# A change to a kernel

A Trainium2 kernel in Tile for eight cores. Each change is traced through the code before it is run; then its result is given, and at the end why.

## The inputs

From the reference program:

~~~python
D_MODEL = 1024
BATCH = 1
SEQ = 512
DEPTH = 2
CTX_LEN = 256
GRID_W = 64
HEAD_DIM = 64
D_MIX = D_MODEL
NA_HEADS = D_MIX // (4 * HEAD_DIM)
NA_WIDTH = NA_HEADS * HEAD_DIM
CONV_CH = D_MIX // 4
WA_HEADS = D_MIX // (2 * HEAD_DIM)
WA_KV_HEADS = WA_HEADS // 4
WA_QW = WA_HEADS * HEAD_DIM
WA_KVW = WA_KV_HEADS * HEAD_DIM
NA_WIN_ROWS = 8
NA_WIN_COLS = 16
CONV_WIDTH = 3
WA_WINDOW = 128
WA_BLOCK = 128
FFN_DIM = 4 * D_MODEL
ROPE_BASE = 10000.0
EPS = 1e-6
NEG_INF = -1e30
IN_SPLITS = (NA_WIDTH, NA_WIDTH, NA_WIDTH, CONV_CH, CONV_CH, CONV_CH, WA_QW, WA_KVW, WA_KVW)
IN_OFF = tuple(int(v) for v in np.cumsum((0,) + IN_SPLITS))
IN_WIDTH = IN_OFF[-1]
kernel_name = "hymba_natten_shortconv_swa_prefix_dit"
_drawn_inputs = setup_float32
def setup_float32(seed: int = 0) -> dict:
    key = jax.random.key(0)
    ks = jax.random.split(key, 21)
    f32 = jnp.float32
    def nrm(k, shape, s):
        return jax.random.normal(k, shape, f32) * s
    return {
        "x": nrm(ks[0], (BATCH, SEQ, D_MODEL), 1.0),
        "c": nrm(ks[1], (BATCH, D_MODEL), 1.0),
        "ctx": nrm(ks[2], (BATCH, CTX_LEN, D_MODEL), 1.0),
        "c_ctx": nrm(ks[3], (D_MODEL,), 1.0),
        "w_mod": nrm(ks[4], (DEPTH, D_MODEL, 6 * D_MODEL), 0.5 * D_MODEL ** -0.5),
        "b_mod": nrm(ks[5], (DEPTH, 6 * D_MODEL), 0.02),
        "g_norm1": 1.0 + nrm(ks[6], (DEPTH, D_MODEL), 0.02),
        "g_norm2": 1.0 + nrm(ks[7], (DEPTH, D_MODEL), 0.02),
        "w_in": nrm(ks[8], (DEPTH, D_MODEL, IN_WIDTH), D_MODEL ** -0.5),
        "na_q_gain": 1.0 + nrm(ks[9], (DEPTH, HEAD_DIM), 0.02),
        "na_k_gain": 1.0 + nrm(ks[10], (DEPTH, HEAD_DIM), 0.02),
        "na_rpb": nrm(ks[11], (DEPTH, NA_HEADS, 2 * NA_WIN_ROWS - 1, 2 * NA_WIN_COLS - 1), 0.1),
        "conv_w": nrm(ks[12], (DEPTH, CONV_WIDTH, CONV_CH), CONV_WIDTH ** -0.5),
        "conv_bias": nrm(ks[13], (DEPTH, CONV_CH), 0.02),
        "wa_q_gain": 1.0 + nrm(ks[14], (DEPTH, HEAD_DIM), 0.02),
        "wa_k_gain": 1.0 + nrm(ks[15], (DEPTH, HEAD_DIM), 0.02),
        "wa_sink": nrm(ks[16], (DEPTH, WA_HEADS), 0.5),
        "g_out": 1.0 + nrm(ks[17], (DEPTH, D_MIX), 0.02),
        "w_o": nrm(ks[18], (DEPTH, D_MIX, D_MODEL), D_MIX ** -0.5),
        "w_fc1": nrm(ks[19], (DEPTH, D_MODEL, FFN_DIM), D_MODEL ** -0.5),
        "w_fc2": nrm(ks[20], (DEPTH, FFN_DIM, D_MODEL), FFN_DIM ** -0.5),
    }
def setup_float32(seed=0):
    import zlib
    import numpy as np
    out = dict(_drawn_inputs(seed))
    spreads = {}
    factors = {'g_norm1': 6.416,
     'g_norm2': 4.627,
     'na_q_gain': 8.0,
     'na_k_gain': 8.0,
     'na_rpb': 8.0,
     'conv_bias': 64.0,
     'wa_q_gain': 8.0,
     'wa_k_gain': 8.0,
     'wa_sink': 8.0,
     'g_out': 6.621}
    for name, (base, spread) in spreads.items():
        noise = np.random.default_rng([zlib.crc32(name.encode()), seed]).standard_normal(out[name].shape)
        drawn = base * np.exp(spread * noise) if base else spread * noise
        out[name] = __import__('jax').numpy.asarray(drawn.astype(out[name].dtype))
    for name, factor in factors.items():
        out[name] = (out[name] * factor).astype(out[name].dtype)
    return out
def setup_inputs():
    return {k: jnp.asarray(v).astype(jnp.bfloat16) for k, v in setup_float32(0).items()}
~~~

## The kernel

This version passes the check below. Parts that the changes do not touch are left out, as marked.

~~~python
import numpy as np
import ml_dtypes
import concourse.bass as bass
from concourse import mybir
A = mybir.AluOpType
AF = mybir.ActivationFunctionType
# ... lines 7 to 12 stand in the diff
EPS = 1e-6
NEG = -1e30
T0 = 32
def input_shard_spec():
    return {
        "x": (None, None, ALL),
        "ctx": (None, None, ALL),
        "g_norm1": (None, ALL),
        "g_norm2": (None, ALL),
        "na_rpb": (None, J4, None, None),
        "conv_w": (None, None, J4),
        "conv_bias": (None, J4),
        "wa_sink": (None, J4),
        "w_o": (None, None, ALL),
# ... lines 27 to 29 left out
def _tables():
    d = np.arange(64)
    inv = 10000.0 ** (-(np.arange(16) / 16.0))
# ... lines 33 to 58 left out
    cs = np.clip(c - 8, 0, 48)
    ok = (c[None] >= cs[:, None]) & (c[None] < cs[:, None] + 16)
    nm = np.where(ok, 0.0, NEG).astype(np.float32)
    nm = np.concatenate([nm, nm])
    eh = np.zeros((31, 128), np.float32)
    eh[np.arange(31), 78 - np.arange(31)] = 1.0
    sel = np.zeros((2, 24, 2, 128), np.float32)
    for p in range(2):
        for r in range(p, 8, 2):
            sel[p, 3 * r, 0, :] = 1.0 / 512
            sel[p, 3 * r + 1, 1, 64:] = 1.0 / 256
            sel[p, 3 * r + 2, 1, :64] = 1.0 / 256
    ind = np.zeros((128, 2, 3), np.float32)
    ind[:, 0, 0] = 1.0
    ind[64:, 1, 1] = 1.0
    ind[:64, 1, 2] = 1.0
    return rope, sq, wm, nm, eh, sel, ind
def kernel(tc, ins, outs):
    nc = tc.nc
    out = outs[0]
# ... lines 79 to 91 stand in the diff
    j_s, p_s, g_s = pid_s // 2, pid_s % 2, pid_s // 4
    p_t = nc.tensor.snap(pid_t % 2)
    t128 = nc.tensor.snap(p_t * 128)
    t256 = nc.tensor.snap(p_t * 256)
    from contextlib import ExitStack
    with ExitStack() as es:
        W = es.enter_context(tc.sbuf_pool(name="weights", bufs=1))
        C = es.enter_context(tc.sbuf_pool(name="consts", bufs=1))
        K = es.enter_context(tc.sbuf_pool(name="keep", bufs=1))
        T = es.enter_context(tc.sbuf_pool(name="tmp", bufs=2))
        PS = es.enter_context(tc.psum_pool(name="ps", bufs=1))
        def b1(name="b1"):
            return PS.tile([128, 512], F32, name=name, tag="b1", bufs=4)
        def b2(name="b2"):
# ... lines 106 to 122 stand in the diff
        load_mod(0, 1)
        load_mod(0, 0)
        adma(out=v1[16:28], in_=ins["b_mod"].rearrange("l (m c) -> (l m) c", m=6)[:, bass.ds(pid_a * 128, 128)])
        adma(out=v1[28:30], in_=ins["g_norm1"][:, :])
        adma(out=v1[30:32], in_=ins["g_norm2"][:, :])
        win = [W.tile([128, 8, 10, 64], BF, name=f"win{l}") for l in range(2)]
        wo = [W.tile([128, 4, 2, 128], BF, name=f"wo{l}") for l in range(2)]
        w1 = [W.tile([128, 8, 512], BF, name=f"w1{l}") for l in range(2)]
        w2 = [W.tile([128, 4, 1024], BF, name=f"w2{l}") for l in range(2)]
        def load_win(l):
            src = ins["w_in"][l].rearrange("(k p) c -> p k c", p=128)
            for b in (1, 2, 0, 3, 4, 5):
                dma(out=win[l][:, :, (7, 1, 2, 9, 6, 8)[b]], in_=src[:, :, bass.ds(j_s * 64 + 256 * b, 64)])
                if b == 1:
                    dma(out=win[l][:, :, 0], in_=src[:, :, bass.ds(g_s * 64 + 2048, 64)])
                if b == 2:
                    dma(out=win[l][:, :, 3], in_=src[:, :, bass.ds(g_s * 64 + 2176, 64)])
                    dma(out=win[l][:, :, 4:6].rearrange("p k a c -> p k (a c)"), in_=src[:, :, bass.ds(j_s * 128 + 1536, 128)])
        def load_wo(l):
            s = ins["w_o"][l]
            dma(out=wo[l][:, :, 0], in_=s[512:1024].rearrange("(j p) c -> p j c", p=128))
            dma(out=wo[l][64:128, :, 1], in_=s[0:256].rearrange("(j p) c -> p j c", p=64))
            dma(out=wo[l][0:64, :, 1], in_=s[256:512].rearrange("(j p) c -> p j c", p=64))
        def load_ffn(l):
# ... lines 147 to 184 stand in the diff
            load_mod(1, m)
# ... lines 186 to 201 stand in the diff
        nc.vector.memset(zmask[:], 0.0)
        xT = [K.tile([128, 256], F32, name=f"xT{c}") for c in range(3)]
        for c in range(3):
            pt = PS.tile([128, 512], F32, name="b1", tag="b1", bufs=4)
            ptb = pt[:].bitcast(BF)
# ... lines 207 to 242 stand in the diff
        nc.tensor.transpose(pvb[:, 0:32], v1[:], identb[0:32, 0:32])
        vT1 = C.tile([128, 32], F32, name="vT1")
        nc.vector.tensor_copy(vT1[:], pvb[:, 0:32])
        cm = C.tile([128, 16], F32, name="cm")
        nc.vector.tensor_scalar(cm[:], vT1[:, 0:16], -80.0, None, A.max)
        nc.scalar.activation(cm[:], cm[:], AF.Exp, scale=-1.0)
        nc.vector.tensor_scalar(cm[:], cm[:], 1.0, None, A.add)
        nc.vector.reciprocal(cm[:], cm[:])
        silu = C.tile([128, 8, 2], HF, name="silu")
        nc.vector.tensor_tensor(silu[:].rearrange("p k c -> p c k"), cm[:].rearrange("p (c k) -> p c k", c=2),
                                vT1[:, 0:16].rearrange("p (c k) -> p c k", c=2), A.mult)
        mod = [C.tile([128, 6, 2], F32, name=f"mod{l}") for l in range(2)]
        amp = [C.tile([128, 2, 2], F32, name=f"amp{l}") for l in range(2)]
        def modulate(l, ms_):
            ps = b1()
            for m in ms_:
                for k in range(8):
                    nc.tensor.matmul(ps[:, 2 * m:2 * m + 2], lhsT=wmod[l][:, k, m], rhs=silu[:, k], start=(k == 0), stop=(k == 7))
            lo, hi = min(ms_), max(ms_) + 1
            nc.vector.tensor_tensor(mod[l][:, lo:hi], ps[:, 2 * lo:2 * hi].rearrange("p (m c) -> p m c", c=2),
                                    vT1[:, 16 + 6 * l + lo:16 + 6 * l + hi].unsqueeze(2).to_broadcast([128, hi - lo, 2]), A.add)
            for n in range(2):
                if 3 * n + 1 in ms_:
# ... lines 266 to 279 stand in the diff
        for l in range(1):
            nc.gpsimd.memset(hc[l][:, :, T0 - 1:T0], 0.0)
            nc.gpsimd.memset(hc[l][:, :, T0 + 256:T0 + 257], 0.0)
# ... lines 283 to 294 stand in the diff
        vT2 = C.tile([128, 18], F32, name="vT2")
# ... lines 296 to 327 stand in the diff
        vx = [K.tile([128, 4, 128], HF, name=f"vx{l}") for l in range(2)]
        def blk(l, k, t):
            return win[l][:, k, 2 * t:2 * t + 2].rearrange("p a c -> p (a c)")
        def proj(l, t, rhs_of, n):
            ps = b1()
            for k in range(8):
                nc.tensor.matmul(ps[:, 0:n], lhsT=blk(l, k, t), rhs=rhs_of(k), start=(k == 0), stop=(k == 7))
            return ps
        def head_norm(ps, n, p0=0):
            rows = slice(p0, 128)
            sq = T.tile([128, 256], BF, name="sqh")
            nc.scalar.activation(sq[rows, 0:n], ps[rows, 0:n], AF.Square)
            pm = b1()
            nc.tensor.matmul(pm[rows, 0:n], lhsT=hmean[rows, p0:128], rhs=sq[rows, 0:n], start=True, stop=True)
            r = T.tile([128, 256], F32, name="rs_h")
            nc.scalar.activation(r[rows, 0:n], pm[rows, 0:n], AF.Ln, bias=eps_t[rows])
            nc.scalar.activation(r[rows, 0:n], r[rows, 0:n], AF.Exp, scale=-0.5)
            return r
        def scaled(dst, ps, gain, r, n, p0=0):
            nc.vector.scalar_tensor_tensor(dst, ps[p0:128, 0:n], gain, r[p0:128, 0:n], A.mult, A.mult)
        def rope(ps, r, gain, tab, dsts):
            qn = T.tile([128, 256], HF, name="qn")
# ... lines 350 to 358 left out
        def kv(l, c):
            h, base = (hc[l], T0) if c == 0 else (hx[l], T0 + 256 * (c - 1))
            ps = proj(l, 0, lambda k: h[:, k, base:base + 256], 256)
            r = head_norm(ps, 256)
            gain = vT2[:, 6 + l:7 + l]
            if c == 0:
                scaled(kTc[l][:], ps, gain, r, 256)
            else:
                rope(ps, r, gain, rk[:, :, 256 * (c - 1):256 * c], [(kTx[l][:, 256 * (c - 1):256 * c], 0, 128)])
            pv_ = b1()
            for t in range(2):
                for k in range(8):
                    nc.tensor.matmul(pv_[:, 128 * t:128 * t + 128], lhsT=h[:, k, base + 128 * t:base + 128 * t + 128], rhs=blk(l, k, 1), start=(k == 0), stop=(k == 7))
            dst = vc[l][:, 0:2] if c == 0 else vx[l][:, 2 * (c - 1):2 * c]
            nc.scalar.copy(dst, pv_[:, 0:256].rearrange("p (t c) -> p t c", t=2))
        def qconv(l, is_x):
            if is_x:
                n, h, off = 256, hx[l], t256
            else:
                n, h, off = 128, hc[l], t128
            qw = T.tile([64, 2, 256], HF, name="qw")
            ps = proj(l, 2, lambda k: h[:, k, bass.ds(off + T0, n)], n)
            r = head_norm(ps, n)
            gain = vT2[:, 4 + l:5 + l]
            if is_x:
                rope(ps, r, gain, rq, [(qw[:, 0, :], 0, 64), (qw[:, 1, :], 64, 64)])
            else:
                for hh in range(2):
                    s = slice(64 * hh, 64 * hh + 64)
# ... lines 388 to 394 stand in the diff
            hi = slice(0, 64)
            nc.scalar.copy(cx[hi, 0:n + 2], ps5[64:128, 0:n + 2])
            u = T.tile([128, 258], F32, name="cu", bufs=1)
            nc.vector.tensor_tensor(u[hi, 0:n + 2], ps5[hi, 0:n + 2], cx[hi, 0:n + 2], A.mult)
            y = T.tile([128, 256], F32, name="cy", bufs=1)
            cw = lambda t: vT2[hi, 10 + 3 * l + t:11 + 3 * l + t]
            nc.vector.tensor_scalar(y[hi, 0:n], u[hi, 0:n], cw(0), vT2[hi, 16 + l:17 + l], A.mult, A.add)
            for t in (1, 2):
                nc.vector.scalar_tensor_tensor(y[hi, 0:n], u[hi, t:t + n], cw(t), y[hi, 0:n], A.mult, A.add)
# ... lines 404 to 409 stand in the diff
            nc.vector.tensor_tensor_reduce(out=ms[:, 0:nk], in0=S[:, 0:nk], in1=mask, scale=1.0,
                                           scalar=sink_ap if sink_ap is not None else -3.0e38, op0=A.add, op1=A.max, accum_out=m[:])
            n = nk
            if sink_ap is not None:
                nc.vector.tensor_copy(ms[:, nk:nk + 1], sink_ap)
                n = nk + 1
            nm_ = T.tile([128, 1], F32, name="negm", bufs=4)
            nc.vector.tensor_scalar(nm_[:], m[:], -1.0, None, A.mult)
            P = T.tile([128, 776], HF, name="P", tag="P", bufs=2)
            s = T.tile([128, 1], F32, name="ssum", bufs=4)
            nc.scalar.activation(P[:, 0:n], ms[:, 0:n], AF.Exp, bias=nm_[:], accum_out=s[:])
            rc = T.tile([128, 1], F32, name="rcp", bufs=4)
            nc.vector.reciprocal(rc[:], s[:])
            nc.vector.tensor_scalar(P[:, 0:nk], P[:, 0:nk], rc[:], None, A.mult)
            pt = b1("pt")
            ptb = pt[:].bitcast(HF)
            for kt in range(nk // 128):
                nc.tensor.transpose(ptb[:, 128 * kt:128 * kt + 128], P[:, 128 * kt:128 * kt + 128], ident)
            return ptb[:, 0:nk].rearrange("p (k q) -> p k q", q=128)
        def attention(l, is_x, qw, qn, o2):
            ni = 2 if is_x else 1
# ... lines 431 to 437 stand in the diff
                S = b2()
                lq = qn[nr, 128 * i:128 * i + 128]
                nc.tensor.matmul(S[:, 0:256], lhsT=lq, rhs=kTc[l][nr, :], start=True, stop=True)
                if is_x:
                    nc.tensor.matmul(S[:, 256:512], lhsT=lq, rhs=kTx[l][nr, 0:256], start=True, stop=True)
                    nc.tensor.matmul(S[:, 512:768], lhsT=lq, rhs=kTx[l][nr, 256:512], start=True, stop=True)
                pt = softmax_block(S, 128 * kN, nbias[:, l, i, 0:128 * kN], None, "n")
                nc.vector.tensor_copy(ptn[:, 0:kN, 128 * i:128 * i + 128], pt)
            for h in range(2):
                for i in range(ni):
                    S = b2()
                    lq = qw[:, h, 128 * i:128 * i + 128]
                    nc.tensor.matmul(S[:, 0:256], lhsT=lq, rhs=kTc[l][wr, :], start=True, stop=True)
                    if is_x:
                        nc.tensor.matmul(S[:, 256:512], lhsT=lq, rhs=kTx[l][wr, bass.ds(t128, 256)], start=True, stop=True)
                        nc.tensor.matmul(S[:, 512:640], lhsT=lq, rhs=kTx[l][wr, bass.ds(t128 + 256, 128)], start=True, stop=True)
                    pt = softmax_block(S, 128 * kW, wm[:, i, 0:128 * kW], sink[:, 2 * l + h:2 * l + h + 1], "w")
                    nc.scalar.copy(ptw[:, 0:kW, h, 128 * i:128 * i + 128], pt)
            po = b1("po")
            for kt in range(kN):
                lv = vc[l][:, kt, 0:64] if kt < 2 else vx[l][:, kt - 2, 0:64]
                nc.tensor.matmul(po[64:128, 0:nq], lhsT=lv, rhs=ptn[:, kt, 0:nq], start=(kt == 0), stop=(kt == kN - 1))
            nc.vector.tensor_copy(o2[64:128, 0:nq], po[64:128, 0:nq])
            pw = b1("pw")
            pwv = pw[0:64, 0:2 * nq].rearrange("p (h q) -> p h q", h=2)
            for kt in range(kW):
                if kt < 2:
                    lv = vc[l][:, kt, 64:128]
                else:
                    lv = vx[l][:, bass.ds(p_t + (kt - 2), 1), 64:128].rearrange("p o c -> p (o c)")
                nc.tensor.matmul(pwv, lhsT=lv, rhs=ptw[:, kt, :, 0:nq], start=(kt == 0), stop=(kt == kW - 1))
            o1 = T.tile([128, 256], F32, name="o1")
# ... lines 470 to 477 stand in the diff
            nc.scalar.activation(sq[:, 0, 0:n], o1[:, 0:n], AF.Square)
            nc.scalar.activation(sq[:, 1, 0:n], o2[:, 0:n], AF.Square)
# ... lines 480 to 489 stand in the diff
                nc.tensor.matmul(pm[:, t * n:t * n + n], lhsT=sel[:, t], rhs=sg[:], start=True, stop=True)
            r = T.tile([128, 512], F32, name="rs_o", bufs=1)
            nc.scalar.activation(r[:, 0:2 * n], pm[:, 0:2 * n], AF.Ln, bias=eps_t[:])
            nc.scalar.activation(r[:, 0:2 * n], r[:, 0:2 * n], AF.Exp, scale=-0.5)
# ... lines 494 to 500 stand in the diff
            if c == 0:
# ... lines 502 to 508 stand in the diff
                    for t in range(2):
                        nc.tensor.matmul(ps[:, 0:256], lhsT=wo[l][:, j, t], rhs=ox[l][:, 2 * j + c - 1, 256 * t:256 * t + 256],
# ... lines 511 to 534 stand in the diff
                for m in range(4):
                    for k in range(4):
                        nc.tensor.matmul(ps[:, 256 * m:256 * m + 256], lhsT=w2[l][:, k, 512 * hf + 128 * m:512 * hf + 128 * m + 128], rhs=hm[:, k], start=(k == 0), stop=(k == 3))
                    if m % 2 == 1:
                        d = y[:, 4 * hf + m - 1:4 * hf + m + 1].rearrange("p a b -> p (a b)")
                        s_ = ps[:, 256 * (m - 1):256 * (m + 1)]
                        if m == 1:
# ... lines 542 to 591 stand in the diff
            ffn_out(1, c)
            xb = T.tile([128, 256], BF, name="xb")
            nc.vector.tensor_copy(xb[:], xT[c][:])
            pt = b1("pt")
            ptb = pt[:].bitcast(BF)
            for t in range(2):
                nc.tensor.transpose(ptb[:, 128 * t:128 * t + 128], xb[:, 128 * t:128 * t + 128], identb)
            xt = T.tile([128, 2, 128], BF, name="xt")
            nc.vector.tensor_copy(xt[:].rearrange("p t c -> p (t c)"), ptb[:, 0:256])
            fin = K.tile([128, 2, 8, 128], BF, name="fin", tag="ya", bufs=2)
            gather(fin[:], xt[:], "R p t c -> S p t R c")
            dma(out=out[0, 256 * (c - 1):256 * c].rearrange("(t p) c -> p t c", p=128), in_=fin[:].rearrange("p t r c -> p t (r c)"))
~~~

## The check

Each version is built for the chip and then run in the instruction-level simulator with its race detector on. The run must end, and the outputs must be finite and agree with the reference within bounds. A version can fail by a data race, a semaphore race, a deadlock, NaN or inf, wrong values, a read of memory that it has not written, or a refusal by the build. The simulator fills memory that was never written with NaN and refuses most reads of bytes that still belong to an earlier tile. Tile gives a tile its slot at its first write; tiles of one tag take their slots in the order in which the code first writes them, while other ready work may be reordered; a deadlock over slots is found when the kernel is built. The race detector takes semaphore waits and drains, with what follows from them, as order. Queue order serves between TensorE's matmuls and transposes, except in the row-tile case below; on another engine it does not order a compute instruction's write after an earlier compute instruction's read, whatever the distance. It also counts as data races, when nothing orders them, two engines on one PSUM bank and 32-partition quadrant, reads included; two matmuls from different row tiles of one tiling mode into one bank and quadrant; and two Pool instructions in which different Q7 cores both read or both write the same 16 partitions, the cores being counted from each operand's start partition. A wait on an engine's compute instruction covers its earlier compute instructions. Most reads of SBUF or PSUM bytes last written under another tensor's name are refused, padding included.

## Change 1, to the kernel above

~~~diff
--- before.py
+++ after.py
@@ -7,6 +7,7 @@
 BF = mybir.dt.bfloat16
 F32 = mybir.dt.float32
 HF = mybir.dt.float16
+FR = mybir.dt.float32r
 ALL = ("core_a", "core_b", "hbm")
 J4 = ("core_a", "core_b")
 GROUPS = [list(range(8))]
@@ -79,13 +80,18 @@
     rope_np, sq_np, wm_np, nm_np, eh_np, sel_np, ind_np = _tables()
     bf = lambda a: np.ascontiguousarray(a).astype(ml_dtypes.bfloat16)
     hf = lambda a: np.ascontiguousarray(a).astype(np.float16)
-    sq_d = nc.inline_tensor(hf(sq_np), "c_sq")
+    cn = np.zeros((128, 584), np.uint16)
+    cn[:, 0:384] = hf(sq_np.reshape(128, 384)).view(np.uint16)
+    cn[:, 384:390] = bf(ind_np.reshape(128, 6)).view(np.uint16)
+    cn[:, 390:454] = bf(nm_np).view(np.uint16)
+    cn[0:31, 454:582] = bf(eh_np).view(np.uint16)
+    off = np.zeros((128, 2), np.float32)
+    off[0, 1] = off[1, 0] = -30000.0
+    cn[:, 582:584] = bf(off).view(np.uint16)
+    cn_d = nc.inline_tensor(cn.view(ml_dtypes.bfloat16), "c_small")
     rope_d = nc.inline_tensor(hf(rope_np), "c_rope")
     wm_d = nc.inline_tensor(bf(wm_np), "c_wm")
-    nm_d = nc.inline_tensor(bf(nm_np), "c_nm")
-    eh_d = nc.inline_tensor(bf(eh_np), "c_eh")
     sel_d = nc.inline_tensor(np.ascontiguousarray(sel_np), "c_sel")
-    ind_d = nc.inline_tensor(bf(ind_np), "c_ind")
     pid_s = nc.sync.partition_id()
     pid_a = nc.scalar.partition_id()
     pid_t = nc.tensor.partition_id()
@@ -106,17 +112,21 @@
             return PS.tile([128, 1024], F32, name=name, tag="b2", bufs=2)
         dma = nc.sync.dma_start
         nc.scalar.preload_act_table_set("natural_log_exp_and_others")
-        sqc = C.tile([128, 3, 128], HF, name="sqc")
+        cs = C.tile([128, 584], BF, name="cs")
         xin = T.tile([128, 6, 128], BF, name="xin", tag="P", bufs=2)
         v1 = C.tile([32, 128], BF, name="v1")
         v2 = C.tile([18, 128], BF, name="v2")
         nc.gpsimd.memset(v2[:], 0.0)
+        adma = nc.scalar.dma_start
         dma(out=xin[:, 2:6], in_=ins["x"][0].rearrange("(t p) c -> p t c", p=128))
         dma(out=xin[:, 0:2], in_=ins["ctx"][0].rearrange("(t p) c -> p t c", p=128))
-        adma = nc.scalar.dma_start
+        adma(out=cs[:], in_=cn_d[:, :])
         adma(out=v1[0:8], in_=ins["c"].rearrange("o (k p) -> (o k) p", p=128))
         adma(out=v1[8:16], in_=ins["c_ctx"].rearrange("(k p) -> k p", p=128))
-        adma(out=sqc[:], in_=sq_d[:, :, :])
+        sqc = cs[:, 0:384].bitcast(HF).rearrange("p (a c) -> p a c", a=3)
+        ind = cs[:, 384:390].rearrange("p (a c) -> p a c", a=2)
+        nm = cs[:, 390:454]
+        eh = cs[0:31, 454:582]
         wmod = [W.tile([128, 8, 6, 128], BF, name="wmod", tag="wmod") for l in range(2)]
         def load_mod(l, m):
             dma(out=wmod[l][:, :, m], in_=ins["w_mod"][l].rearrange("(k p) c -> p k c", p=128)[:, :, bass.ds(pid_s * 128 + m * 1024, 128)])
@@ -147,38 +157,31 @@
             dma(out=w1[l][:], in_=ins["w_fc1"][l].rearrange("(k p) c -> p k c", p=128))
             dma(out=w2[l][:], in_=ins["w_fc2"][l].rearrange("(k p) c -> p k c", p=128))
         load_win(0)
-        j_a, p_a = pid_a // 2, pid_a % 2
-        adma(out=v2[0:2], in_=ins["g_out"][:, bass.ds(j_a * 128 + 512, 128)])
-        adma(out=v2[2:4, 64:128], in_=ins["g_out"][:, bass.ds(j_a * 64, 64)])
-        adma(out=v2[2:4, 0:64], in_=ins["g_out"][:, bass.ds(j_a * 64 + 256, 64)])
-        adma(out=v2[4:6, 0:64], in_=ins["wa_q_gain"][:, :])
-        adma(out=v2[4:6, 64:128], in_=ins["wa_q_gain"][:, :])
-        adma(out=v2[6:8, 64:128], in_=ins["na_k_gain"][:, :])
-        adma(out=v2[6:8, 0:64], in_=ins["wa_k_gain"][:, :])
-        adma(out=v2[8:10, 64:128], in_=ins["na_q_gain"][:, :])
-        adma(out=v2[10:16, 0:64], in_=ins["conv_w"].rearrange("l t c -> (l t) c"))
-        adma(out=v2[16:18, 0:64], in_=ins["conv_bias"][:, :])
-        sink_b = C.tile([128, 4], BF, name="sink_b")
-        adma(out=sink_b[:], in_=ins["wa_sink"].rearrange("l h -> (l h)").partition_broadcast(128))
-        ind = C.tile([128, 2, 3], BF, name="ind")
-        adma(out=ind[:], in_=ind_d[:, :, :])
-        sel = C.tile([24, 2, 128], F32, name="sel")
-        adma(out=sel[:], in_=sel_d[bass.ds(p_a, 1)].rearrange("o r t c -> (o r) t c"))
-        rpb_in = C.tile([22, 31], BF, name="rpb_in")
-        for l in range(2):
-            adma(out=rpb_in[11 * l:11 * l + 11], in_=ins["na_rpb"][l, 0][bass.ds(4 - p_a * 4, 11), :])
-        eh = C.tile([31, 128], BF, name="eh")
-        adma(out=eh[:], in_=eh_d[:, :])
-        nm = C.tile([128, 64], BF, name="nm")
-        adma(out=nm[:], in_=nm_d[:, :])
-        for m in range(2, 6):
-            load_mod(0, m)
+        dma(out=v2[0:2], in_=ins["g_out"][:, bass.ds(j_s * 128 + 512, 128)])
+        dma(out=v2[2:4, 64:128], in_=ins["g_out"][:, bass.ds(j_s * 64, 64)])
+        dma(out=v2[2:4, 0:64], in_=ins["g_out"][:, bass.ds(j_s * 64 + 256, 64)])
+        dma(out=v2[4:6, 0:64], in_=ins["wa_q_gain"][:, :])
+        dma(out=v2[4:6, 64:128], in_=ins["wa_q_gain"][:, :])
+        dma(out=v2[6:8, 64:128], in_=ins["na_k_gain"][:, :])
+        dma(out=v2[6:8, 0:64], in_=ins["wa_k_gain"][:, :])
+        dma(out=v2[8:10, 64:128], in_=ins["na_q_gain"][:, :])
+        dma(out=v2[10:16, 0:64], in_=ins["conv_w"].rearrange("l t c -> (l t) c"))
+        dma(out=v2[16:18, 0:64], in_=ins["conv_bias"][:, :])
         rk = C.tile([128, 2, 512], HF, name="rk")
         dma(out=rk[:], in_=rope_d[0].rearrange("a p t -> p a t"))
         rq = C.tile([128, 2, 256], HF, name="rq")
         dma(out=rq[:], in_=rope_d[1].rearrange("a p t -> p a t")[:, :, bass.ds(p_s * 256, 256)])
         wm = C.tile([128, 2, 640], BF, name="wm")
         dma(out=wm[:], in_=wm_d[bass.ds(p_s, 1)].rearrange("o q i k -> (o q) i k"))
+        rpb_in = C.tile([22, 31], BF, name="rpb_in")
+        for l in range(2):
+            dma(out=rpb_in[11 * l:11 * l + 11], in_=ins["na_rpb"][l, 0][bass.ds(4 - p_s * 4, 11), :])
+        sink_b = C.tile([128, 4], BF, name="sink_b")
+        dma(out=sink_b[:], in_=ins["wa_sink"].rearrange("l h -> (l h)").partition_broadcast(128))
+        sel_f = T.tile([24, 2, 128], F32, name="sel_f", tag="sto", bufs=1)
+        dma(out=sel_f[:], in_=sel_d[bass.ds(p_s, 1)].rearrange("o r t c -> (o r) t c"))
+        for m in range(2, 6):
+            load_mod(0, m)
         load_wo(0)
         load_ffn(0)
         for m in range(6):
@@ -186,16 +189,18 @@
         load_win(1)
         load_wo(1)
         load_ffn(1)
-        ident, rot, hmean = sqc[:, 0], sqc[:, 1], sqc[:, 2]
+        ident, rot, hmean = sqc[:, 0, :], sqc[:, 1, :], sqc[:, 2, :]
         identb = C.tile([128, 128], BF, name="identb")
         nc.vector.tensor_copy(identb[:], ident)
         identb = identb[:]
+        offs = C.tile([2, 2], F32, name="offs")
+        nc.vector.tensor_copy(offs[:], cs[0:2, 582:584])
         hmean = C.tile([128, 128], BF, name="hmeanb")
-        nc.vector.tensor_copy(hmean[:], sqc[:, 2])
+        nc.vector.tensor_copy(hmean[:], sqc[:, 2, :])
         eps_t = C.tile([128, 1], F32, name="eps_t")
         nc.vector.memset(eps_t[:], EPS)
-        o8 = C.tile([8, 128], F32, name="o8")
-        nc.vector.memset(o8[:], 1.0 / 1024)
+        o8 = C.tile([8, 128], FR, name="o8")
+        nc.vector.memset(o8[:].bitcast(F32), 1.0 / 1024)
         ones = C.tile([128, 1], BF, name="ones")
         nc.vector.memset(ones[:], 1.0)
         zmask = C.tile([128, 256], BF, name="zmask")
@@ -207,36 +212,38 @@
             for t in range(2):
                 nc.tensor.transpose(ptb[:, t * 128:(t + 1) * 128], xin[:, 2 * c + t], identb)
             nc.vector.tensor_copy(xT[c][:], ptb[:, 0:256])
-        def rstd_of(ps_ap, shape, name, p0=0, pn=128):
-            r = T.tile([128] + shape, F32, name=name)
-            v = r[p0:p0 + pn]
-            nc.scalar.activation(v, ps_ap, AF.Ln, bias=eps_t[p0:p0 + pn])
-            nc.scalar.activation(v, v, AF.Exp, scale=-0.5)
-            return r
-        uid = [0]
         def gather(dst, src, pattern):
             with tc.collective(replica_groups=GROUPS, shared_outs=[dst], sems=1) as cc:
                 (recv,) = cc.sems
                 kw = {"rearrange": pattern} if "S" in pattern.split("->")[0] else {"repeat": pattern}
                 inc = cc.remote_dma_broadcast_einops(dst, src, remote_sem=recv, **kw)
                 cc.wait_inc(recv, inc, acquire=[dst])
-        def stats(chunks, tag):
+        def send_stats(chunks):
             n = len(chunks)
-            st = T.tile([1, 256], F32, name="st") if n == 1 else T.tile([1, 768], F32, name="st3", tag="ms", bufs=2)
+            st = T.tile([1, 256], FR, name="st") if n == 1 else T.tile([1, 768], FR, name="st3", tag="ms", bufs=2)
             for i, c in enumerate(chunks):
                 sq = T.tile([128, 256], BF, name="sq")
                 nc.scalar.activation(sq[:], xT[c][:], AF.Square)
                 ps = b1()
                 nc.tensor.matmul(ps[0:1, 0:256], lhsT=ones[:], rhs=sq[:], start=True, stop=True)
                 nc.vector.tensor_copy(st[:, i * 256:(i + 1) * 256], ps[0:1, 0:256])
-            uid[0] += 1
-            sg = K.tile([8, 256 * n], F32, name=f"sg{n}", tag=f"sg{n}", bufs=4 if n == 1 else 1)
+            sg = K.tile([8, 256 * n], FR, name="sg", tag="sg" if n == 1 else "h2", bufs=4 if n == 1 else 3)
             gather(sg[:], st[:, 0:256 * n], "R p f -> S (R p) f")
+            return sg
+        def log_ms(sg, i):
+            ps = b1()
+            nc.tensor.matmul(ps[:, 0:256], lhsT=o8[:], rhs=sg[:, i * 256:(i + 1) * 256], start=True, stop=True)
+            r = T.tile([128, 256], F32, name="ln_x")
+            nc.scalar.activation(r[:], ps[:, 0:256], AF.Ln, bias=eps_t[:])
+            return r
+        def stats(chunks):
+            sg = send_stats(chunks)
             res = []
-            for i, c in enumerate(chunks):
-                ps = b1()
-                nc.tensor.matmul(ps[:, 0:256], lhsT=o8[:], rhs=sg[:, i * 256:(i + 1) * 256], start=True, stop=True)
-                res.append(rstd_of(ps[:, 0:256], [256], "rs_x"))
+            for i in range(len(chunks)):
+                r = log_ms(sg, i)
+                rs = T.tile([128, 256], F32, name="rs_x")
+                nc.scalar.activation(rs[:], r[:], AF.Exp, scale=-0.5)
+                res.append(rs)
             return res
         pv = b1()
         pvb = pv[:].bitcast(BF)
@@ -266,14 +273,14 @@
                     nc.vector.tensor_scalar(amp[l][:, n], mod[l][:, 3 * n + 1], 1.0, vT1[:, 28 + 2 * n + l:29 + 2 * n + l], A.add, A.mult)
         def cond(c):
             return 1 if c == 0 else 0
-        def make_h(l, n, c, rs):
+        def make_h(l, c, rs):
             t = T.tile([128, 256], F32, name="hpre")
             k = cond(c)
-            nc.vector.scalar_tensor_tensor(t[:], xT[c][:], amp[l][:, n, k:k + 1], rs[:, 0:256], A.mult, A.mult)
+            nc.vector.scalar_tensor_tensor(t[:], xT[c][:], amp[l][:, 0, k:k + 1], rs[:], A.mult, A.mult)
             h = T.tile([128, 256], HF, name="hown", bufs=3)
-            nc.vector.tensor_scalar(h[:], t[:], mod[l][:, 3 * n, k:k + 1], None, A.add)
+            nc.vector.tensor_scalar(h[:], t[:], mod[l][:, 0, k:k + 1], None, A.add)
             return h
-        rs0 = stats([0, 1, 2], "a")
+        rs0 = stats([1, 2, 0])
         modulate(0, [0, 1])
         hc = [K.tile([128, 8, 320], HF, name="hc")] * 2
         hx = [K.tile([128, 8, 576], HF, name="hx")] * 2
@@ -283,12 +290,11 @@
             nc.gpsimd.memset(hx[l][:, :, T0 - 1:T0], 0.0)
             nc.gpsimd.memset(hx[l][:, :, T0 + 512:T0 + 513], 0.0)
         def send_h1(l, c, rs):
-            h = make_h(l, 0, c, rs)
+            h = make_h(l, c, rs)
             dst = hc[l][:, :, T0:T0 + 256] if c == 0 else hx[l][:, :, T0 + 256 * (c - 1):T0 + 256 * c]
             gather(dst, h[:], "R p f -> S p R f")
-        for c in range(3):
-            send_h1(0, c, rs0[c])
-        modulate(0, [2, 3, 4, 5])
+        for i, c in enumerate((1, 2, 0)):
+            send_h1(0, c, rs0[i])
         pv2 = b1()
         pv2b = pv2[:].bitcast(BF)
         nc.tensor.transpose(pv2b[:, 0:18], v2[:], identb[0:18, 0:18])
@@ -296,32 +302,10 @@
         nc.vector.tensor_copy(vT2[:], pv2b[:, 0:18])
         nc.vector.tensor_scalar(vT2[:, 4:6], vT2[:, 4:6], 0.125, None, A.mult)
         nc.vector.tensor_scalar(vT2[:, 8:10], vT2[:, 8:10], 0.125, None, A.mult)
+        sel = C.tile([24, 2, 128], FR, name="sel")
+        nc.vector.tensor_copy(sel[:], sel_f[:])
         sink = C.tile([128, 4], F32, name="sink")
         nc.vector.tensor_copy(sink[:], sink_b[:])
-        prp = b1()
-        prpb = prp[:].bitcast(BF)
-        nc.tensor.transpose(prpb[0:31, 0:22], rpb_in[:], identb[0:22, 0:22])
-        rpbT = C.tile([31, 22], BF, name="rpbT")
-        nc.vector.tensor_copy(rpbT[:], prpb[0:31, 0:22])
-        tz = T.tile([128, 2, 12, 64], BF, name="tz", tag="ms", bufs=2)
-        nc.gpsimd.memset(tz[:], 0.0)
-        for g in range(4):
-            ps = b1()
-            for kk in range(16):
-                kc = 16 * g + kk
-                for a in range(2):
-                    nc.tensor.matmul(ps[64 * a:64 * a + 64, kk * 22:kk * 22 + 22], lhsT=eh[:, 63 - kc:127 - kc], rhs=rpbT[:], start=True, stop=True)
-            for a in range(2):
-                h_ = slice(64 * a, 64 * a + 64)
-                nc.vector.tensor_tensor(
-                    tz[h_, :, a:a + 11, 16 * g:16 * g + 16],
-                    ps[h_, 0:352].rearrange("p (k l s) -> p l s k", k=16, l=2),
-                    nm[h_, 16 * g:16 * g + 16].unsqueeze(1).unsqueeze(1).to_broadcast([64, 2, 11, 16]), A.add)
-        nbias = C.tile([128, 2, 2, 768], BF, name="nbias")
-        for l in range(2):
-            for i in range(2):
-                nc.gpsimd.memset(nbias[:, l, i, 0:256], 0.0)
-                nc.gpsimd.tensor_copy(nbias[:, l, i, 256:768], tz[:, l, 3 - 2 * i:11 - 2 * i, :].rearrange("p s k -> p (s k)"))
         kTc = [K.tile([128, 256], HF, name=f"kTc{l}") for l in range(2)]
         kTx = [K.tile([128, 512], HF, name=f"kTx{l}") for l in range(2)]
         vc = [K.tile([128, 2, 128], HF, name=f"vc{l}") for l in range(2)]
@@ -388,7 +372,7 @@
                     nc.vector.scalar_tensor_tensor(qw[:, hh, 0:n], ps[s, 0:n], gain[s], r[s, 0:n], A.mult, A.mult)
             ps4 = proj(l, 3, lambda k: h[:, k, bass.ds(off + T0, n)], n)
             r4 = head_norm(ps4, n, 64)
-            qn = T.tile([128, 256], HF, name="qna")
+            qn = T.tile([128, 256], HF, name="qna", bufs=1)
             scaled(qn[64:128, 0:n], ps4, vT2[64:128, 8 + l:9 + l], r4, n, 64)
             ps5 = proj(l, 4, lambda k: h[:, k, bass.ds(off + (T0 - 1), n + 2)], n + 2)
             cx = T.tile([128, 258], F32, name="cx", bufs=1)
@@ -404,6 +388,30 @@
             o2 = T.tile([128, 256], F32, name="o2")
             nc.vector.tensor_tensor(o2[hi, 0:n], ps4[hi, 0:n], y[hi, 0:n], A.mult)
             return qw, qn, o2
+        nbias = C.tile([128, 2, 2, 768], BF, name="nbias")
+        def na_bias():
+            prp = b1()
+            prpb = prp[:].bitcast(BF)
+            nc.tensor.transpose(prpb[0:31, 0:22], rpb_in[:], identb[0:22, 0:22])
+            rpbT = C.tile([31, 22], BF, name="rpbT")
+            nc.vector.tensor_copy(rpbT[:], prpb[0:31, 0:22])
+            tz = T.tile([128, 2, 12, 64], BF, name="tz", tag="ms", bufs=2)
+            for g in range(4):
+                ps = b1()
+                for kk in range(16):
+                    kc = 16 * g + kk
+                    for a in range(2):
+                        nc.tensor.matmul(ps[64 * a:64 * a + 64, kk * 22:kk * 22 + 22], lhsT=eh[:, 63 - kc:127 - kc], rhs=rpbT[:], start=True, stop=True)
+                for a in range(2):
+                    h_ = slice(64 * a, 64 * a + 64)
+                    nc.vector.tensor_tensor(
+                        tz[h_, :, a:a + 11, 16 * g:16 * g + 16],
+                        ps[h_, 0:352].rearrange("p (k l s) -> p l s k", k=16, l=2),
+                        nm[h_, 16 * g:16 * g + 16].unsqueeze(1).unsqueeze(1).to_broadcast([64, 2, 11, 16]), A.add)
+            for l in range(2):
+                for i in range(2):
+                    nc.gpsimd.memset(nbias[:, l, i, 0:256], 0.0)
+                    nc.gpsimd.tensor_copy(nbias[:, l, i, 256:768], tz[:, l, 3 - 2 * i:11 - 2 * i, :].rearrange("p s k -> p (s k)"))
         def softmax_block(S, nk, mask, sink_ap, name):
             ms = T.tile([128, 776], F32, name="ms", tag="ms", bufs=2)
             m = T.tile([128, 1], F32, name="m", bufs=4)
@@ -431,7 +439,7 @@
             nq = 128 * ni
             kW = 5 if is_x else 2
             kN = 6 if is_x else 2
-            ptw = T.tile([128, 5, 2, 256], HF, name="ptw", bufs=1)
+            ptw = T.tile([128, 5, 2, 256], HF, name="ptw", tag="ptw", bufs=1)
             ptn = T.tile([128, 6, 256], HF, name="ptn", bufs=1)
             wr, nr = slice(0, 64), slice(64, 128)
             for i in range(ni):
@@ -470,8 +478,8 @@
             for h in range(2):
                 nc.vector.tensor_copy(o1[64 * h:64 * h + 64, 0:nq], pwv[:, h])
             return o1
-        oc = K.tile([128, 8, 256], HF, name="oc")
         ox = [K.tile([128, 8, 512], HF, name="ox")] * 2
+        ocs = []
         def mix_send(l, is_x, o1, o2):
             n = 256 if is_x else 128
             sq = T.tile([128, 2, 256], BF, name="sqo", bufs=1)
@@ -480,10 +488,9 @@
             ps = b1()
             for t in range(2):
                 nc.tensor.matmul(ps[0:3, 0:n], lhsT=ind[:, t], rhs=sq[:, t, 0:n], start=(t == 0), stop=(t == 1))
-            st = T.tile([3, 256], F32, name="sto", bufs=1)
+            st = T.tile([3, 256], FR, name="sto", tag="sto", bufs=1)
             nc.vector.tensor_copy(st[:, 0:n], ps[0:3, 0:n])
-            uid[0] += 1
-            sg = K.tile([24, n], F32, name="sgo", tag=f"sgo{n}")
+            sg = K.tile([24, n], FR, name="sgo", tag=f"sgo{n}")
             gather(sg[:], st[:, 0:n], "R p f -> S (R p) f")
             pm = b1()
             for t in range(2):
@@ -494,7 +501,9 @@
             op = T.tile([128, 512], HF, name="op", bufs=1)
             nc.vector.scalar_tensor_tensor(op[:, 0:n], o1[:, 0:n], vT2[:, l:l + 1], r[:, 0:n], A.mult, A.mult)
             nc.vector.scalar_tensor_tensor(op[:, n:2 * n], o2[:, 0:n], vT2[:, 2 + l:3 + l], r[:, n:2 * n], A.mult, A.mult)
-            dst = ox[l] if is_x else oc
+            if not is_x:
+                ocs.append(T.tile([128, 8, 256], HF, name="oc", tag="ptw", bufs=1))
+            dst = ox[l] if is_x else ocs[0]
             gather(dst[:], op[:, 0:2 * n], "R p f -> S p R f")
         def w_o(l, c):
             ps = b1()
@@ -502,7 +511,7 @@
                 for hf in range(2):
                     for j in range(4):
                         for t in range(2):
-                            nc.tensor.matmul(ps[:, 128 * hf:128 * hf + 128], lhsT=wo[l][:, j, t], rhs=oc[:, 2 * j + hf, 128 * t:128 * t + 128],
+                            nc.tensor.matmul(ps[:, 128 * hf:128 * hf + 128], lhsT=wo[l][:, j, t], rhs=ocs[0][:, 2 * j + hf, 128 * t:128 * t + 128],
                                              start=(j == 0 and t == 0), stop=(j == 3 and t == 1))
             else:
                 for j in range(4):
@@ -511,24 +520,42 @@
                                          start=(j == 0 and t == 0), stop=(j == 3 and t == 1))
             k = cond(c)
             nc.vector.scalar_tensor_tensor(xT[c][:], ps[:, 0:256], mod[l][:, 2, k:k + 1], xT[c][:], A.mult, A.add)
-        h2 = {}
-        def send_h2(l, c):
-            (rs,) = stats([c], "b")
-            h = make_h(l, 1, c, rs)
-            h2[l, c] = K.tile([128, 8, 256], HF, name="h2", bufs=3)
-            gather(h2[l, c][:], h[:], "R p f -> S p R f")
+        h2, rs2, inv = {}, {}, {}
+        def send_z(l, c):
+            k = cond(c)
+            z = T.tile([128, 256], BF, name="z")
+            nc.vector.tensor_scalar(z[:], xT[c][:], amp[l][:, 1, k:k + 1], None, A.mult)
+            h2[l, c] = K.tile([128, 8, 256], BF, name="h2", tag="h2", bufs=3)
+            gather(h2[l, c][:], z[:], "R p f -> S p R f")
+            sg = send_stats([c])
+            r = log_ms(sg, 0)
+            inv[l, c] = T.tile([2, 256], BF, name="inv")
+            nc.scalar.activation(inv[l, c][:], r[0:2], AF.Exp, scale=0.5, bias=offs[:, k:k + 1])
+            rs2[l, c] = T.tile([128, 256], F32, name="rs2", bufs=3)
+            nc.scalar.activation(rs2[l, c][:], r[:], AF.Exp, scale=-1.0)
+        b1r = [C.tile([2, 512], HF, name=f"b1r{l}") for l in range(2)]
+        def ffn_bias(l):
+            s2 = T.tile([128, 2], HF, name="s2")
+            nc.vector.tensor_copy(s2[:], mod[l][:, 3])
+            s2g = K.tile([128, 8, 2], HF, name="s2g")
+            gather(s2g[:], s2[:], "R p f -> S p R f")
+            ps = b1()
+            for k in range(8):
+                nc.tensor.matmul(ps[0:2, :], lhsT=s2g[:, k], rhs=w1[l][:, k], start=(k == 0), stop=(k == 7))
+            nc.vector.tensor_copy(b1r[l][:], ps[0:2, :])
         ya = {}
         def ffn(l, c):
             hh = h2[l, c]
-            hm = T.tile([128, 4, 256], BF, name="hm")
+            hm = T.tile([128, 4, 256], BF, name="hm", bufs=1)
             ps = b2()
             for m in range(4):
                 for k in range(8):
-                    nc.tensor.matmul(ps[:, 256 * m:256 * m + 256], lhsT=w1[l][:, k, 128 * m:128 * m + 128], rhs=hh[:, k], start=(k == 0), stop=(k == 7))
+                    nc.tensor.matmul(ps[:, 256 * m:256 * m + 256], lhsT=w1[l][:, k, 128 * m:128 * m + 128], rhs=hh[:, k], start=(k == 0), stop=False)
+                nc.tensor.matmul(ps[:, 256 * m:256 * m + 256], lhsT=b1r[l][:, 128 * m:128 * m + 128], rhs=inv[l, c][:], start=False, stop=True)
                 if m % 2 == 1:
-                    rl = T.tile([128, 512], HF, name="rl")
+                    rl = T.tile([128, 512], BF, name="rl")
                     nc.scalar.activation(rl[:], ps[:, 256 * (m - 1):256 * (m + 1)], AF.Relu)
-                    nc.vector.tensor_tensor(hm[:, m - 1:m + 1].rearrange("p a b -> p (a b)"), rl[:], rl[:], A.mult)
+                    nc.vector.scalar_tensor_tensor(hm[:, m - 1:m + 1].rearrange("p a b -> p (a b)"), ps[:, 256 * (m - 1):256 * (m + 1)], 0.0, rl[:], A.max, A.mult)
             y = T.tile([128, 8, 256], BF, name="ypart", bufs=1)
             for hf in range(2):
                 ps = b2()
@@ -542,50 +569,54 @@
                             nc.scalar.copy(d, s_)
                         else:
                             nc.vector.tensor_copy(d, s_)
-            ya[l, c] = K.tile([128, 8, 256], BF, name="ya", bufs=2)
+            ya[l, c] = K.tile([128, 8, 256], BF, name="ya", tag="ya", bufs=2)
             gather(ya[l, c][:], y[:], "R p S f -> S p R f")
         def ffn_out(l, c):
             ps = b1()
             for r in range(8):
                 nc.tensor.matmul(ps[:, 0:256], lhsT=identb, rhs=ya[l, c][:, r], start=(r == 0), stop=(r == 7))
             k = cond(c)
-            nc.vector.scalar_tensor_tensor(xT[c][:], ps[:, 0:256], mod[l][:, 5, k:k + 1], xT[c][:], A.mult, A.add)
-        kv(0, 0)
-        qw, qn, o2 = qconv(0, False)
-        o1 = attention(0, False, qw, qn, o2)
+            t = T.tile([128, 256], F32, name="hpre")
+            nc.vector.scalar_tensor_tensor(t[:], ps[:, 0:256], mod[l][:, 5, k:k + 1], rs2[l, c][:], A.mult, A.mult)
+            nc.vector.tensor_tensor(xT[c][:], xT[c][:], t[:], A.add)
         kv(0, 1)
         kv(0, 2)
         xq = qconv(0, True)
-        mix_send(0, False, o1, o2)
-        w_o(0, 0)
-        send_h2(0, 0)
+        kv(0, 0)
+        na_bias()
         xo1 = attention(0, True, *xq)
-        ffn(0, 0)
         mix_send(0, True, xo1, xq[2])
-        ffn_out(0, 0)
-        modulate(1, [0, 1, 2, 3, 4, 5])
-        (rs,) = stats([0], "c")
+        modulate(0, [2, 3, 4, 5])
         for c in (1, 2):
             w_o(0, c)
-            send_h2(0, c)
-        send_h1(1, 0, rs)
-        ffn(0, 1)
-        kv(1, 0)
-        ffn_out(0, 1)
-        (rs,) = stats([1], "c")
-        send_h1(1, 1, rs)
-        ffn(0, 2)
+            send_z(0, c)
+        ffn_bias(0)
+        for c in (1, 2):
+            ffn(0, c)
+        cq = qconv(0, False)
+        co1 = attention(0, False, *cq)
+        mix_send(0, False, co1, cq[2])
+        w_o(0, 0)
+        send_z(0, 0)
+        modulate(1, [0, 1, 2, 3, 4, 5])
+        ffn_bias(1)
+        for c in (1, 2):
+            ffn_out(0, c)
+            (rs,) = stats([c])
+            send_h1(1, c, rs)
+        ffn(0, 0)
         kv(1, 1)
-        ffn_out(0, 2)
-        (rs,) = stats([2], "c")
-        send_h1(1, 2, rs)
         kv(1, 2)
         xq = qconv(1, True)
+        ffn_out(0, 0)
+        (rs,) = stats([0])
+        send_h1(1, 0, rs)
+        kv(1, 0)
         xo1 = attention(1, True, *xq)
         mix_send(1, True, xo1, xq[2])
         for c in (1, 2):
             w_o(1, c)
-            send_h2(1, c)
+            send_z(1, c)
         for c in (1, 2):
             ffn(1, c)
         for c in (1, 2):
~~~

### Trace

1. The hunks, in the diff's order.
 - Header: `FR` is float32r.
 - Constants: `c_sq`, `c_ind`, `c_nm`, `c_eh` and new `off` are packed into `cn` (128 x 584, 16-bit).
 - Loads: `cs` replaces `sqc`, with views `sqc`, `ind`, `nm`, `eh`. Small loads move from the scalar queue to sync; `sel_f` borrows tag `sto`.
 - `offs` is new; `o8` becomes FR.
 - Statistics split into `send_stats`, `log_ms`, `stats`. `sg` is FR, the three-chunk form in tag `h2`.
 - `make_h` serves norm 1 only; first order is 1, 2, 0; `modulate(0, [2..5])` moves later; `sel` is an FR copy.
 - `na_bias` becomes a function without the `tz` memset; `qna` gets bufs=1.
 - `oc` moves into tag `ptw`; `st`/`sgo` become FR.
 - `send_z`, `ffn_bias`, rank-2 bias matmul, `rs2`, `inv`; new main order.

2. Packing. `sq` fills 0:384, `ind` 384:390, `nm` 390:454, `eh` 454:582 on rows 0:31, `off` 582:584; 584 is the width. `eh[:, 63 - kc:127 - kc]` runs from 63:127 (kc=0) through 31:95 (kc=32) to 0:64 (kc=63), inside 128. `ind[:, t]` gives three columns, as before. One DMA writes all of `cs` before any view is read, and every view belongs to `cs`. Closed.

3. Moved loads. `j_s`, `p_s` come from `pid_s`, the sync engine's own value, and these DMAs use `nc.sync.dma_start`. No remaining printed line needs `j_a` or `p_a`. The range `4 - p_s * 4` starts at 4 or 0, as before. The gpsimd memset of `v2` precedes its loads in the code, so the partial rows are ordered after it. `sel_f` (1024 B) is first in `sto`; its reader `nc.vector.tensor_copy(sel[:], sel_f[:])` stands before the first `sto` tile of `mix_send`. Closed.

4. Does removing `memset(tz)` leave unwritten bytes? The lower half writes s 0:11, the upper 1:12, for all 64 columns over g=0..3. Reads are `3 - 2 * i:11 - 2 * i`: 3:11 for i=0, 1:9 for i=1. Their union 1:11 is written in both halves. The 0:256 part of `nbias` has its own memset. Closed by those ranges.

5. Are the float32r operands legal? Both operands of each such matmul are FR: `o8` with `sg`, `sel` with `sg`. `st` is produced by a VectorE copy into FR, `sel` likewise. `o8` is memset through an F32 view with 1/1024, a power of two that rounding cannot change. The gather moves FR to FR. The Trainium skill's DMA page says a float32r source is read as float32, so a float32r destination always casts, and a casting DMA must be issued from GpSimd. Which engine `remote_dma_broadcast_einops` uses is not in the printed code, so a refusal by the build stays possible, as it does over the F32-typed writer of `o8`. No printed line shows one.

6. The new FFN algebra. Before: h = z·rs + shift. Now relu(w1·h)² = rs²·relu(w1·z + (w1·shift)/rs)², since rs > 0. `inv` is exp(0.5 ln) = 1/rs; `rs2` is exp(-ln) = rs². The factor rs² depends only on the token, so applying it after w2 and the sum over ranks in `ffn_out` is exact, and it multiplies `mod[:, 5]` before the residual add. `hm` is max(ps,0)·relu(ps), the square.

7. Is the right condition chosen? `s2` holds `mod[l][:, 3]` as two columns, so `b1r` row 0 is x and row 1 is ctx. For c=1, k=0: the bias column is (0, -30000), so `inv` row 1 is exp of a hugely negative number, 0. For c=0, k=1: (-30000, 0), so row 0 is 0. The page on activations gives exp as ~0 far negative and -Inf to 0, hence no NaN. `offs` rows 0:2 match `r[0:2]`. All rows of `r` are alike because `o8` broadcasts. Closed.

8. Range and rounding. Unnormalised squares could leave fp16, but `rl` is now BF and `hm` was BF already. `z` and `inv` in bf16 cost about 0.4% per element; `w1` is bf16 already. A serious divergence does not follow.

9. PSUM in `ffn`. `ps` spans two banks; m=0 and m=1 share the first. Each group runs start at k=0, then seven more, then the rank-2 matmul with `start=False, stop=True`; m=1's start comes only after m=0's group ends, so clearing bits does no harm. Do K=128 and K=2 matmuls count as different row tiles? Both start at row 0 and use different tile heights, hence not different row tiles of one tiling mode. The readers: ScalarE makes `rl` from bank 0, and VectorE's `scalar_tensor_tensor` consumes `rl`, so it waits for ScalarE before touching that bank; PE is then in the other bank. One PSUM input only. Closed.

10. Slots.
 - `h2`, 3 slots: `sg3`, (0,1), (0,2), then (0,0) takes `sg3`'s after `log_ms`; (1,1) follows `ffn(0,1)`, (1,2) follows `ffn(0,2)`.
 - `ya`, 2: (0,1), (0,2); (0,0) follows `ffn_out(0,1)`; (1,1) follows `ffn_out(0,2)`, (1,2) follows `ffn_out(0,0)`; each `fin` follows `ffn_out(1,c)`.
 - `inv`, 2: the third, in `send_z(0,0)`, follows `ffn(0,1)`. `rs2`, 3: (1,1) follows `ffn_out(0,1)`.
 - `ptw`, 1: x layer 0, ctx, `oc`, x layer 1. The ctx `ptw` is last read by the `pwv` matmuls before `oc` is gathered, and `w_o(0, 0)` reads `oc` before layer 1. `oc` is a shared output named in `shared_outs`.
 - `qna`, 1: read in `attention` before the next `qconv`.

11. `rs_x` has 2 slots and `stats([1, 2, 0])` makes 3. The third Exp waits for `make_h` of chunk 1, which needs `rs0[0]` and `modulate(0, [0, 1])`; neither needs the third Exp, and its PSUM tile is already freed by `Ln` into `ln_x`. No cycle.

12. `wmod` is one tag with one slot, so `load_mod(1, m)` waits for the later `modulate(0, [2, 3, 4, 5])`. That needs only `load_mod(0, 2..5)`, earlier on the queue, and `silu`. The layer-1 weights behind it are first used in `ffn_bias(1)`. No cycle.

13. Shared `hc`, `hx`. `send_h1(1, c)` for c=1,2 rewrites `hx` after `qconv(0, True)`; `send_h1(1, 0)` rewrites `hc` after `qconv(0, False)`. Each `kv` and `qconv` reads of them only what was gathered, or set by the memsets, before it. `kTc[0]` is written by `kv(0, 0)` before the first attention. `mod[0][:, 2]` is ready before `w_o(0, 1)`, `mod[1]` before `send_h1(1, 1)`.

14. Space, by change: added `rs2` 3072, `ln_x` 2048, `inv` 1024, `z` 1024, `b1r` 2048, small ones near 128; 9344. Freed: `oc` 4096, `sg3` 3072, `hm` 2048, `qna` 512; 9728. `cs` 1168 replaces about 1184. The total falls slightly.

15. Weighing. Nothing certain was found. The riskiest access is the single-slot sharing of `oc` with `ptw`, closed by the `pwv` reads before the gather and `w_o(0, 0)` before layer 1. What remains open is a refusal over float32r in the gather or `o8`. The forecast is a pass.

Verdict before the run: it passes the check (chance of passing: 77 in 100).

### Result

The version passed the check.

## Why change 1 passed

A near version deadlocked:

~~~text
concourse.bass_interp.DeadlockException: Deadlock detected!
Tile oc_354 (needed by I-1322, InstRemoteDMABroadcastHostgenTriggerAnt from kernel.py::216) is waiting for a slot of tag 'ya' of pool 'keep' (bufs=2); all of that tag's slots are held by ya_1086, ya_1174.
If the tiles on a line above must be live at the same time, raise bufs= for their tag or give some of them another tag.
Core 0, ins I-1324, InstRemoteDMABroadcastHostgenTriggerAnt from kernel.py::219 deadlocked waiting for instruction I-1322, InstRemoteDMABroadcastHostgenTriggerAnt from kernel.py::216 to complete in instruction I-1324
[cut]
~~~

From that version to this one:

~~~diff
--- before.py
+++ after.py
@@ -440,5 +440,5 @@
             kW = 5 if is_x else 2
             kN = 6 if is_x else 2
-            ptw = T.tile([128, 5, 2, 256], HF, name="ptw", bufs=1)
+            ptw = T.tile([128, 5, 2, 256], HF, name="ptw", tag="ptw", bufs=1)
             ptn = T.tile([128, 6, 256], HF, name="ptn", bufs=1)
             wr, nr = slice(0, 64), slice(64, 128)
@@ -479,6 +479,6 @@
                 nc.vector.tensor_copy(o1[64 * h:64 * h + 64, 0:nq], pwv[:, h])
             return o1
-        oc = K.tile([128, 8, 256], HF, name="oc", tag="ya", bufs=2)
         ox = [K.tile([128, 8, 512], HF, name="ox")] * 2
+        ocs = []
         def mix_send(l, is_x, o1, o2):
             n = 256 if is_x else 128
@@ -502,5 +502,7 @@
             nc.vector.scalar_tensor_tensor(op[:, 0:n], o1[:, 0:n], vT2[:, l:l + 1], r[:, 0:n], A.mult, A.mult)
             nc.vector.scalar_tensor_tensor(op[:, n:2 * n], o2[:, 0:n], vT2[:, 2 + l:3 + l], r[:, n:2 * n], A.mult, A.mult)
-            dst = ox[l] if is_x else oc
+            if not is_x:
+                ocs.append(T.tile([128, 8, 256], HF, name="oc", tag="ptw", bufs=1))
+            dst = ox[l] if is_x else ocs[0]
             gather(dst[:], op[:, 0:2 * n], "R p f -> S p R f")
         def w_o(l, c):
@@ -510,5 +512,5 @@
                     for j in range(4):
                         for t in range(2):
-                            nc.tensor.matmul(ps[:, 128 * hf:128 * hf + 128], lhsT=wo[l][:, j, t], rhs=oc[:, 2 * j + hf, 128 * t:128 * t + 128],
+                            nc.tensor.matmul(ps[:, 128 * hf:128 * hf + 128], lhsT=wo[l][:, j, t], rhs=ocs[0][:, 2 * j + hf, 128 * t:128 * t + 128],
                                              start=(j == 0 and t == 0), stop=(j == 3 and t == 1))
             else:
~~~

The place where this change could most easily have broken is the slot of `oc`, which loses its own tile and must share. What keeps it right is the line `ocs.append(T.tile([128, 8, 256], HF, name="oc", tag="ptw", bufs=1))`. The first writes of tag `ptw` then run: x layer 0, ctx layer 0, `oc`, x layer 1. The ctx `ptw` is last read by the `pwv` matmuls, whose result reaches `op`, which the gather into `oc` sends; `w_o(0, 0)` reads `oc` before the layer 1 attention. Each slot's release therefore depends only on earlier work.

The near version put `oc` in tag `ya` with two slots. In the main order `ffn(0, 1)` and `ffn(0, 2)` come before `mix_send(0, False, ...)`, so two `ya` tiles are first written before `oc`. They are read only by `ffn_out(0, c)`, which the code writes after `send_z(0, 0)`. The message says `oc_354` waits while `ya_1086` and `ya_1174` hold every slot, and that I-1324, from the broadcast line of `gather`, waits for I-1322, from its `with tc.collective` line. The holders' release lies behind that stalled write: the `b1` tile of `ffn_out(0, 1)` is first written after the `b1` tile of `w_o(0, 0)`, whose matmuls read `oc`. The rule, from the message, is that a tile needing a slot, when all of its tag's slots are held, waits until a holder of its tag is released.

On a chip. No chip run of this version is shown, and a pass in the simulator leaves that open.

The trace in hindsight. The forecast was right. Step 10 decided it, by listing the `ptw` order and its last reads.

Step 9 holds in "PE is then in the other bank" for the readers of the first bank, since m=2 and m=3 use the second; for m=3's readers, which read the second bank, `hf`'s matmuls go to another `b2` tile. Step 14's "`inv` 1024, `z` 1024" stands: 256 x 2 bytes x 2 slots gives 1024 each.

The result settles the float32r doubt of step 5, which rested on an unprinted engine for the gather: the build accepted it. Step 8's claim on rounding was a judgement, now supported by the run. Step 12's "needs only" leaves out the `b1` tile of `modulate`, whose first write follows those of the earlier `b1` tiles; none of these needs a layer-1 weight, so its conclusion stands.

To carry over. When a tile is moved into another tile's tag, list that tag's first writes in code order and check, for each write that must wait for a holder's slot, that the holder's last read or write does not depend on it, whether through data, through the order of first writes in another tag or in any other way.
